# A change to a kernel

A Trainium2 kernel in raw Bass. Each change is traced through the code before it is run; then its result is given, and at the end why.

## The inputs

From the reference program:

~~~python
D_MODEL = 1024
BATCH = 1
SEQ = 256
DEPTH = 1
ROPE_THETA = 500000.0
NORM_EPS = 1e-6
BLOCK_Q = 128
MLA_HEADS = 8
MLA_NOPE_DIM = 64
MLA_ROPE_DIM = 32
MLA_QK_DIM = MLA_NOPE_DIM + MLA_ROPE_DIM
MLA_V_DIM = 64
MLA_Q_RANK = 384
MLA_KV_RANK = 256
MLA_WIDTH = MLA_HEADS * MLA_V_DIM
DIFF_HEADS = 4
DIFF_HEAD_DIM = 64
DIFF_V_DIM = 2 * DIFF_HEAD_DIM
DIFF_ROT_DIM = DIFF_HEAD_DIM // 4
DIFF_QK_WIDTH = DIFF_HEADS * 2 * DIFF_HEAD_DIM
DIFF_WIDTH = DIFF_HEADS * DIFF_V_DIM
N_BRANCHES = 2
IN_SIZES = (MLA_Q_RANK, MLA_KV_RANK, MLA_ROPE_DIM, DIFF_QK_WIDTH, DIFF_QK_WIDTH, DIFF_WIDTH, N_BRANCHES * D_MODEL)
IN_WIDTH = MLA_Q_RANK + MLA_KV_RANK + MLA_ROPE_DIM + 2 * DIFF_QK_WIDTH + DIFF_WIDTH + N_BRANCHES * D_MODEL
FFN_HIDDEN = ((-(-8 * D_MODEL // 3) + 255) // 256) * 256
GRID_W = 64
CTX_LEN = 256
D_MIX = D_MODEL
D_POOL = D_MIX // 2
POOL_WINDOWS = (2, 4, 8, 16)
POOL_GW = D_POOL // len(POOL_WINDOWS)
D_ATTN = D_MIX - D_POOL
NA_HEADS = 8
NA_KH_MAX = 8
def setup_inputs(seed=0):
    out = dict(first_inputs(seed))
    for name, value in second_inputs(seed + 1).items():
        if name != "x":
            out[name + "_2"] = value
    return out
def setup_inputs(seed=0):
    import zlib
    import numpy as np
    out = dict(_drawn_inputs(seed))
    spreads = {}
    factors = {'norm_mix_g': 2.706,
     'b_gate': 2.768,
     'mla_q_norm_g': 8.0,
     'mla_kv_norm_g': 8.0,
     'diff_lambda_k1': 8.0,
     'diff_lambda_q2': 8.0,
     'diff_subln_g': 5.108,
     'norm_ffn_g': 3.403,
     'ada_b_2': 4.395,
     'norm1_g_2': 4.705,
     'pool_scale_2': 2.796,
     'na_rpb_2': 8.0,
     'norm2_g_2': 8.6}
    for name, (base, spread) in spreads.items():
        noise = np.random.default_rng([zlib.crc32(name.encode()), seed]).standard_normal(out[name].shape)
        drawn = base * np.exp(spread * noise) if base else spread * noise
        out[name] = jnp.asarray(drawn.astype(out[name].dtype))
    for name, factor in factors.items():
        out[name] = (out[name] * factor).astype(out[name].dtype)
    return out
~~~

## The kernel

This version passes the check below. Parts that the changes do not touch are left out, as marked.

~~~python
import math
import numpy as np
import concourse.bass as bass
from concourse import mybir
from concourse.alu_op_type import AluOpType as ALU
F32 = mybir.dt.float32
F32R = mybir.dt.float32r
U32 = mybir.dt.uint32
I32 = mybir.dt.int32
ACT = mybir.ActivationFunctionType
AXX = mybir.AxisListType.X
P = 128
D = 1024
T = 256
NT = T // P
DC = D // P
EPS = 1e-6
THETA = 500000.0
MLA_H, NOPE, ROPE, MLA_V, Q_RANK, KV_RANK = 8, 64, 32, 64, 384, 256
MLA_QK = NOPE + ROPE
DIFF_H, DIFF_D, DIFF_ROT = 4, 64, 16
DIFF_V = 2 * DIFF_D
# ... lines 23 to 25 left out
NA_H, NA_D, GRID_W, NA_KW, NA_KH_MAX = 8, 64, 64, 16, 8
# ... lines 27 to 31 left out
LOWEST = -3.4e38
# ... lines 33 to 38 left out
N_COLS = _at
# ... lines 40 to 42 left out
N_CONST = K_FREQ + N_FREQ
RING_SLOTS = 5
BLOCK = 1024
SLOT = 2 * BLOCK
POOL_SHARE = dict(peer_uT_early=1, w_in2_ctx=1, w_gate=2, w_up=2, w_down=2, peer_wq=1)
# ... lines 48 to 55 left out
OFF = dict(
    gates_T=0, dq=4096, dk=5120, dv=6144, lat=7168, qm=8512, kv=10048, km=12096, lat_hi=13632, lat_lo=14912,
    qm_T=16192, km_T=18240, dq_T=20288, dk_T=21312, o_mla=22336, o_diff=23360,
    xres=24384, xs=26432, score_bufs=26432, prob_T=28480, rope_tmp=29504, rope=30016, small=30304, posi=30688, turns=30696,
# ... lines 60 to 68 left out
class Lane:
    def __init__(self, name, sem):
        self.name, self.sem, self.count, self.steps = name, sem, 0, []
    def __call__(self, issue, *after, signal=True):
        self.steps.append((issue, frozen(after), signal))
        self.count += signal
        return (self.sem, self.count) if signal else None
    def play(self, eng):
        passed = {}
        for issue, after, signal in self.steps:
            for tick in flat(after):
                sem, value = tick
                if passed.get(id(sem), 0) < value:
                    eng.wait_ge(sem, value)
                    passed[id(sem)] = value
            ins = issue(eng)
            if signal is True:
                ins.then_inc(self.sem, 1)
# ... lines 87 to 100 left out
        self.name, self.released = name, None
class Pair:
    def __init__(self, hi, lo):
        self.hi, self.lo = hi, lo
def build(nc, a, out, parked_x, parked_g2, parked_units):
    from contextlib import ExitStack
    ctx = ExitStack()
    with ctx:
        sem = lambda name: ctx.enter_context(nc.semaphore(name))
        def place(name, words, dt=F32, offset=None):
            o = OFF[name] if offset is None else offset
            return nc.alloc_sbuf_tensor_at("sb_" + name, [P, words], dt, offset=SBUF_BASE + 4 * o)[:, :]
        banks = [ctx.enter_context(nc.psum_tensor(f"bank{i}", [P, 512], F32)) for i in range(8)]
        const, cols, stat, pick_T = place("const", N_CONST), place("cols", N_COLS), place("stat", 490), place("pick_T", 3 * T)
        xres, posi = place("xres", NT * D), place("posi", NT, I32)
        pe, act, dve, pool, sp = (Lane(n, sem(f"{n}_done")) for n in ("pe", "act", "dve", "pool", "sp"))
        slot_sem = [sem(f"slot{i}_arrived") for i in range(RING_SLOTS)]
# ... lines 118 to 125 stand in the diff
            return w[r0:r0 + kc * P, c0:c0 + n].rearrange("(c p) n -> p c n", p=P)
        def plan_panel(name, rows, c0, n):
            step = 2 if n > UNIT else 4
            for k0 in range(0, rows // P, step):
                kc = min(step, rows // P - k0)
                plan.append((name, by_chunks(a[name.removesuffix("_ctx").removesuffix("_early")], k0 * P, kc, c0, n), kc, n, True))
        def plan_rows(name, r0):
            for c0 in (0, 512):
                plan.append((name, by_chunks(a[name], r0, 2, c0, 512), 2, 512, True))
        def plan_plain(name, src, kc, n):
            plan.append((name, src, kc, n, False))
        for c0 in (0, LAT // 2):
            plan_panel("w_in", D, c0, LAT // 2)
        for j in range(3):
            plan_panel("w_in", D, LAT + 512 * j, 512)
        for c0 in (0, 384):
            plan_panel("w_uq", Q_RANK, c0, 384)
        for c0 in (0, 512):
            plan_panel("w_ukv", KV_RANK, c0, 512)
        for j in range(8):
# ... lines 146 to 151 stand in the diff
        for u in range(FFN // UNIT):
            plan_panel("w_gate", D, UNIT * u, UNIT)
            plan_panel("w_up", D, UNIT * u, UNIT)
            if u:
                plan_rows("w_down", UNIT * (u - 1))
            if u == CTX_UNIT:
                plan_plain("ctx", a["ctx"].rearrange("(t p) d -> p t d", p=P), 2, D)
        plan_rows("w_down", FFN - UNIT)
        for j in (2, 3):
            plan_panel("w_in2_ctx", D, 512 * j, 512)
# ... lines 162 to 170 stand in the diff
            plan_panel("w_out2", D, 512 * j, 512)
        for j in range(8):
            plan_panel("peer_wq", D, UNIT * j, UNIT)
        N_UNITS = NKEYS * NKEYS // UNIT
        EARLY = SELECT_ORDER.count("E")
        V_LAG = HID_BUFS - 1
        order = [v for e in range(EARLY) for v in (EARLY + e, e)] + list(range(2 * EARLY, N_UNITS))
# ... lines 178 to 191 left out
        issued, taken, n_split = [], [0], [0]
        dram_ready = {}
        def issue(i):
            name, src, kc, n, split = plan[i]
            s = i % RING_SLOTS
            cut = lambda t: t[:, 0:kc * n].rearrange("p (c n) -> p c n", c=kc)
            blk = Block(name)
            before = issued[i - RING_SLOTS] if i >= RING_SLOTS else None
            dst = ring[s]["raw" if split else "full"]
            view = cut(dst) if len(src.shape) == 3 else dst[:, 0:n]
            blk.arrived = (slot_sem[s], 16 * (i // RING_SLOTS + 1))
            sp(lambda e: e.dma_start(view, src).then_inc(slot_sem[s], 16), before, dram_ready.get(name), signal=0)
            if split:
                w = kc * n
                raw, hi, lo = dst[:, 0:w], ring[s]["hi"][:, 0:w], ring[s]["lo"][:, 0:w]
                blk.hi_ready = act(lambda e: e.activation(hi, raw, ACT.Copy), blk.arrived)
                n_split[0] += 1
                lane = pool if n_split[0] % POOL_SHARE.get(name, 4) == 0 else dve
                blk.lo_ready = lane(lambda e: e.tensor_tensor(lo, raw, hi.bitcast(F32), ALU.subtract), blk.hi_ready, blk.arrived)
                blk.hi, blk.lo = cut(ring[s]["hi"]), cut(ring[s]["lo"])
            else:
                blk.view = cut(dst)
            issued.append(blk)
        def use(name, count=1):
            out_ = []
            for _ in range(count):
                i = taken[0]
                taken[0] += 1
                while len(issued) <= min(i + AHEAD, len(plan) - 1):
                    issue(len(issued))
                assert issued[i].name == name, (issued[i].name, name)
                out_.append(issued[i])
            return out_
        free = [(b, None) for b in banks]
        def take():
            return free.pop(0)
        def give(b, tick):
            free.append((b, tick))
# ... lines 230 to 235 left out
        def col(name, c, n=1):
            o, m = COLS[name]
            assert c + n <= m
            return cols[:, o + c:o + c + n]
        ident = const[:, K_IDENT:K_IDENT + P]
        ones = const[:, K_ONES:K_ONES + P]
        iota = const[:, K_IOTA:K_IOTA + P]
        mask = const[:, K_MASK:K_MASK + 2 * P]
        freq = const[:, K_FREQ:K_FREQ + N_FREQ]
# ... lines 245 to 248 left out
        def mm(dst, lhsT, rhs, start, stop, *after, signal=False, shared=False):
            return pe(lambda e: e.matmul(dst, lhsT, rhs, start=start, stop=stop, skip_group_check=shared), *after, signal=signal)
        def turn(dst, src, *after, signal=False):
            n = src.shape[0]
            return pe(lambda e: e.transpose(dst, src, ident[0:n, 0:n]), *after, signal=signal)
        def round_hi(hi, src, *after):
# ... lines 255 to 272 stand in the diff
        def run(steps):
            while True:
                try:
                    next(steps)
                except StopIteration as end:
                    return end.value
        def some_steps(steps, n):
            return [lambda: next(steps, None)] * n
        def inverse_rms(total, width, after):
            n = total.shape[1]
            mean, r = stat_col(n), stat_col(n)
            t0 = dve(lambda e: e.tensor_scalar(mean, total, 1.0 / width, EPS, ALU.mult, ALU.add), after)
            hb = half if n == 1 else half.to_broadcast([P, n])
            t1 = pool(lambda e: e.tensor_tensor(r, mean, hb, ALU.pow), t0, half_set)
            return r, t1
        def squares(src, junk, after, lane):
            total = stat_col()
            if lane is act:
                return total, act(lambda e: e.activation(junk, src, ACT.Square, accum_out=total), after)
            return total, dve(lambda e: e.tensor_tensor_reduce(junk, src, src, 1.0, 0.0, ALU.mult, ALU.add, total), after)
        shifted = place("shifted", 1024)
        shift_free = [None, None]
        def normed_T(*what, **more):
            return run(norm_steps(*what, **more))
        def norm_steps(src, dst, gain, shift, after, gain_ready, tmp_free=None):
# ... lines 298 to 304 stand in the diff
                else:
                    scaled.append(dve(lambda e, t=t, r=r: e.tensor_scalar(xs[:, t, :], src[:, t, :], r, None, ALU.mult), t1, t0))
            yield
            done = []
            for c2 in range(DC // 2):
                bank, was = take()
                for j in range(2):
                    for t in range(NT):
                        c = 2 * c2 + j
                        tk = turn(bank[:, j * T + t * P:j * T + (t + 1) * P], xs[:, t, c * P:(c + 1) * P],
                                  was, scaled, const_in, signal=(j == 1 and t == NT - 1))
                if shift is None:
# ... lines 317 to 326 left out
                else:
# ... lines 328 to 333 left out
                    give(bank, ev)
                    bv = by_chunk(buf)
                    hi_, lo_ = dst.hi[:, 2 * c2:2 * c2 + 2, :], dst.lo[:, 2 * c2:2 * c2 + 2, :]
                    t0 = dve(lambda e, hi_=hi_, bv=bv: e.tensor_copy(hi_, bv), ev)
                    lo = rest_lo(lo_, bv, hi_, t0)
# ... lines 339 to 344 stand in the diff
            ticks = [None] * NT
            for b in range(n_blk):
                blk = use(name)[0]
                k0, kb = 2 * b, min(2, kc - 2 * b)
                for t in range(NT):
                    bank, was = opened[t]
# ... lines 351 to 357 stand in the diff
                        ticks[t] = mm(bank[:, 0:n], x.hi[:, k0 + k, t * P:(t + 1) * P], blk.lo[:, k, :], False, b == n_blk - 1 and k == kb - 1,
                                      blk.lo_ready, signal=(k == kb - 1))
                blk.released = ticks[NT - 1]
                if b < n_blk - 1:
                    yield
            res = []
            for t in range(NT):
                bank, _ = opened[t]
                ev = evacuate(t, bank[:, 0:n], ticks[t])
# ... lines 367 to 369 left out
        def feature_steps(x, ready, kc, name, evacuate):
            bank, was = take()
            n_blk = (kc + 3) // 4
            for b in range(n_blk):
                blk = use(name)[0]
                k0, kb = 4 * b, min(4, kc - 4 * b)
                for j in range(2):
# ... lines 377 to 383 stand in the diff
                        tk = mm(bank[:, j * T:(j + 1) * T], blk.lo[:, k, j * P:(j + 1) * P], x.hi[:, k0 + k, :],
                                False, end and b == n_blk - 1, blk.lo_ready, signal=end, shared=True)
                blk.released = tk
                if b < n_blk - 1:
                    yield
# ... lines 389 to 391 left out
        def token_major(*panel):
            return run(token_steps(*panel))
        def feature_major(*panel):
            return run(feature_steps(*panel))
        def rows_onto(acc, hid, ready, name, first, last):
            for half_ in range(2):
                blk = use(name)[0]
                for t in range(NT):
                    bank, was = acc[2 * half_ + t]
# ... lines 401 to 404 left out
                for t in range(NT):
                    bank, _ = acc[2 * half_ + t]
# ... lines 407 to 417 left out
        def turned(src, dst_of, blocks_of_cols, ready, *after):
            ticks = []
            for i0 in range(0, len(blocks_of_cols), 2):
                group = blocks_of_cols[i0:i0 + 2]
                bank, was = take()
                for j, (c0, n) in enumerate(group):
                    for t in range(NT):
                        tk = turn(bank[0:n, j * T + t * P:j * T + (t + 1) * P], src[:, t, c0:c0 + n], was, ready, *after,
                                  signal=(j == len(group) - 1 and t == NT - 1))
                n = group[0][1]
                dst, got = dst_of(i0, len(group)), by_chunk(bank[0:n, 0:len(group) * T])
                if isinstance(dst, Pair):
                    t0 = round_hi(dst.hi, got, tk)
                    ev = rest_lo(dst.lo, got, dst.hi, t0, tk)
                    ticks.append([t0, ev])
                else:
                    ev = copy(dst[0:n], got, tk)
                    ticks.append(ev)
                give(bank, ev)
            return ticks
        def pair_view(x, i, n):
            return Pair(x.hi[:, i:i + n, :], x.lo[:, i:i + n, :])
        def pair(name, chunks_):
            hi, lo = (place(f"{name}_{w}", chunks_ * T, F32R) for w in ("hi", "lo"))
            return Pair(by_chunk(hi), by_chunk(lo))
# ... lines 443 to 447 left out
        def attention(items, ready, meanwhile=()):
# ... lines 449 to 453 left out
            for i in range(N + 3):
                if i < N:
# ... lines 456 to 464 left out
                    t1 = dve(lambda e, buf=buf, nmax=nmax: e.tensor_reduce(nmax, buf, AXX, ALU.max, negate=True), msk, stat_free[i % 4])
# ... lines 466 to 469 left out
                if i >= 2 and i - 2 < N:
                    it = items[i - 2]
                    kc = it["n"] // P
                    bank, was = take()
# ... lines 474 to 481 left out
                if i >= 3:
                    it = items[i - 3]
                    bank, was = take()
                    kc = it["n"] // P
                    for k in range(kc):
                        tk = mm(bank[:, 0:P], it["pt"][:, k * P:(k + 1) * P], it["values"][k], k == 0, k == kc - 1,
                                was, it["ptt"], it["values_ready"], signal=(k == kc - 1))
                    pt_free[(i - 3) % 2] = tk
                    ev = it["finish"](bank, it["inv"], [tk, it["invt"]])
                    stat_free[(i - 3) % 4] = ev
                    give(bank, ev)
                    out_ticks.append(ev)
                while meanwhile and run * (N + 1) < (i + 1) * steps:
# ... lines 495 to 500 stand in the diff
        rope_w = place("rope", 6 * nf)
        turns = place("turns", nf, I32)
        ang, red, tmp, sin_t, cos_t, nturn = (rope_w[:, i * nf:(i + 1) * nf] for i in range(6))
        tk = None
        for t in range(NT):
            tk = dve(lambda e, t=t: e.tensor_scalar(ang[:, t * N_FREQ:(t + 1) * N_FREQ], freq, posf[:, t:t + 1], None, ALU.mult),
# ... lines 507 to 511 left out
        tk = dve(lambda e: e.tensor_scalar(turns, ang, 1.0 / TWO_PI, None, ALU.mult), tk)
        tk = dve(lambda e: e.tensor_copy(nturn, turns), tk)
        tk = dve(lambda e: e.scalar_tensor_tensor(red, nturn, -c1, ang, ALU.mult, ALU.add), tk)
# ... lines 515 to 522 left out
        tk = wrap(red, tk)
        t_sin = act(lambda e: e.activation(sin_t, red, ACT.Sin), tk)
        tk = dve(lambda e: e.tensor_scalar(ang, red, math.pi / 2, None, ALU.add), tk)
        tk = wrap(ang, tk)
# ... lines 527 to 529 left out
        def rope(v, c0, heads, stride, half_n, f0, after):
            ticks = []
            for t in range(NT):
                w = v[:, t, 0:heads * stride].rearrange("p (h s) -> p h s", s=stride)
                x1, x2 = w[:, :, c0:c0 + half_n], w[:, :, c0 + half_n:c0 + 2 * half_n]
# ... lines 535 to 542 left out
                a1 = tt(tm[3], x1, si, ALU.mult)
                tt(x1, tm[0], tm[1], ALU.subtract, a1)
                rope_last[0] = tt(x2, tm[2], tm[3], ALU.add, a1)
                ticks.append(rope_last[0])
            return ticks
        lam_s, lam_e, lam_neg = stat_col(2), stat_col(2), stat_col()
        lam_junk = stat_col(DIFF_D)
        for i in range(2):
            tk = dve(lambda e, i=i: e.tensor_tensor_reduce(lam_junk, lam_rows[:, 2 * i * DIFF_D:(2 * i + 1) * DIFF_D],
                                                           lam_rows[:, (2 * i + 1) * DIFF_D:(2 * i + 2) * DIFF_D],
                                                           1.0, 0.0, ALU.mult, ALU.add, lam_s[:, i:i + 1]), (s_lam, 16), tk)
        tk = act(lambda e: e.activation(lam_e, lam_s, ACT.Exp), tk)
        tk = dve(lambda e: e.tensor_scalar(lam_neg, lam_e[:, 1:2], -LAMBDA_INIT, None, ALU.add), tk)
# ... lines 556 to 563 stand in the diff
            lat_ready.append(token_major(act_T, xn, DC, "w_in", LAT // 2, lambda t, p, tk, c0=c0: copy(lat[:, t, c0:c0 + LAT // 2], p, tk)))
        kpe = lat[:, :, Q_RANK + KV_RANK:LAT]
        t_kpe = rope(kpe, 0, 1, ROPE, HALF_M, 0, lat_ready)
        dq, dk, dv = (token_buf(n, 512) for n in ("dq", "dk", "dv"))
        km = token_buf("km", 768)
        lat_T = pair("lat", 5)
# ... lines 570 to 583 stand in the diff
                bank, was = take()
                for t in range(NT):
                    tk = turn(bank[:, t * P:(t + 1) * P], lat[:, t, c * P:(c + 1) * P], was, lat_scaled, signal=(t == NT - 1))
                g = cols[:, g0 + c:g0 + c + 1]
                t0 = act(lambda e, c=c, bank=bank, g=g: e.activation(lat_T.hi[:, c, :], bank[:, 0:T], ACT.Copy, scale=g), tk)
                ev = dve(lambda e, c=c, bank=bank, g=g: e.scalar_tensor_tensor(lat_T.lo[:, c, :], bank[:, 0:T], g, lat_T.hi[:, c, :].bitcast(F32),
                                                                               ALU.mult, ALU.subtract), t0, tk)
# ... lines 591 to 597 left out
        for c0 in (0, 384):
# ... lines 599 to 601 left out
        for c0 in (0, 512):
# ... lines 603 to 609 left out
        gates_T = by_chunk(place("gates_T", 4096))
# ... lines 611 to 621 left out
        for src, dst, blocks_, rdy in ((qm, qm_T, [(h * MLA_QK, MLA_QK) for h in range(MLA_H)], t_qm),
                                       (km, km_T, [(h * MLA_QK, MLA_QK) for h in range(MLA_H)], km_ready),
                                       (dq, dq_T, [(h * P, P) for h in range(DIFF_H)], t_dq),
                                       (dk, dk_T, [(h * P, P) for h in range(DIFF_H)], t_dk)):
            att_ready.append(turned(src, lambda i, n, dst=dst: dst[:, i:i + n, :], blocks_, rdy))
        o_mla, o_diff = token_buf("o_mla", 512), token_buf("o_diff", 512)
        items = []
# ... lines 629 to 645 left out
        for h in range(DIFF_H):
            for qb in range(NT):
                for comp in range(2):
                    vals = [dv[:, k, h * P:(h + 1) * P] for k in range(qb + 1)]
                    def fin(p, inv, after, h=h, qb=qb, comp=comp):
                        dst = o_diff[:, qb, h * P:(h + 1) * P]
# ... lines 652 to 656 left out
                        t1 = dve(lambda e: e.scalar_tensor_tensor(dst, o2_buf[i], lam_neg, dst, ALU.mult, ALU.add), t0, lam_ready, o1_tick[h, qb])
# ... lines 658 to 666 left out
        att_done = attention(items, [xn], some_steps(gate_panels(), 12))
        tot = stat_col(NT * DIFF_H)
        tks = []
        for t in range(NT):
            for h in range(DIFF_H):
                i = t * DIFF_H + h
                v = o_diff[:, t, h * P:(h + 1) * P]
                tks.append(dve(lambda e, v=v, i=i: e.tensor_tensor_reduce(rope_tmp[:, 256:384], v, v, 1.0, 0.0, ALU.mult, ALU.add, tot[:, i:i + 1]),
                               att_done, tks[-1:] if tks else None))
        r, t1 = inverse_rms(tot, DIFF_V, tks)
        t_r = dve(lambda e: e.tensor_scalar(r, r, 1.0 - LAMBDA_INIT, None, ALU.mult), t1)
        odn = []
        for t in range(NT):
            for h in range(DIFF_H):
                i = t * DIFF_H + h
                v = o_diff[:, t, h * P:(h + 1) * P]
                odn.append(dve(lambda e, v=v, i=i: e.scalar_tensor_tensor(v, v, r[:, i:i + 1], subln, ALU.mult, ALU.mult), t_r, (s_sub, 16)))
        oa_T, ob_T = pair("oa", 4), pair("ob", 4)
        blocks4 = [(c * P, P) for c in range(4)]
# ... lines 686 to 701 stand in the diff
        x2 = []
        for j in range(2):
            def ev(t, p, tk, j=j):
                v = xr[:, t, 512 * j:512 * (j + 1)]
                return dve(lambda e: e.tensor_tensor(v, p, v, ALU.add), tk, xn)
            x2.append(token_major(merged_T, merged_ready, DC, "w_out", 512, ev))
        hn = normed_T(xr, act_T, col("norm_ffn_g", 0, 8), None, x2, cols_in, tmp_free=att_done)
        ada = {"x": place("ada_x", 6 * D), "c": place("ada_c", 2 * D)}
        ada_tick = {}
        N_ADA, N_EARLY, HALF_C = 6 * D // 512 * 2, 6 * D // 512, DC // 2
        ada_bufs = [place(f"ada_w{i}", 2048, F32, o).rearrange("p (c n) -> p c n", n=512) for i, o in enumerate(OFF["ada_bufs"])]
        ada_was = [[att_done, oa_ready]] * 2 + [x2] * 3
        ada_used = {}
        def ada_slot(i):
            if i < N_EARLY:
# ... lines 717 to 719 left out
        def load_ada(i):
            b, nth, before = ada_slot(i)
            lane = sp if i < N_EARLY else pool
            lane(lambda e: e.dma_start(ada_bufs[b], by_chunks(a["ada_w"], i % 2 * 512, HALF_C, i // 2 * 512, 512)).then_inc(s_ada[b], 16),
               ada_used[before] if nth else ada_was[b], signal=0)
        def ada_steps(first, end, bufs):
            for i in range(first, end):
                b, nth, _ = ada_slot(i)
# ... lines 728 to 753 left out
        mcol = {n: mod[:, i * DC:(i + 1) * DC] for i, n in enumerate(("sh1", "sc1", "csh1", "csc1", "sh2", "sc2"))}
        mod_ready, grow_ready = {}, {}
        g1row, g2row = place("g1row", D), place("g2row", D)
        def summed(who, part):
            return [ada_tick[who, 2 * part], ada_tick[who, 2 * part + 1]]
        def mod_columns(name, who, part):
            tks = []
            for half_ in range(2):
                bank, was = take()
# ... lines 763 to 803 left out
        for u in range(n_units + 1):
            if u < n_units:
# ... lines 806 to 809 left out
                t1 = feature_major(act_T, hn, DC, "w_up", lambda p, tk, hr=hr: dve(lambda e: e.tensor_tensor(hr, p, hr, ALU.mult), tk, t0))
# ... lines 811 to 816 left out
            if u == CTX_UNIT:
# ... lines 818 to 821 left out
                ctx_blk.released = [(act.sem, act.count), (dve.sem, dve.count)]
# ... lines 823 to 825 left out
        for half_ in range(2):
            for t in range(NT):
                bank, _ = acc[2 * half_ + t]
# ... lines 829 to 832 left out
        zx, zc = token_buf("zx", 2048), token_buf("zc", 1024)
        zx_ready, zc_ready = {}, {}
        ada_done = list(ada_tick.values())
        def mixed(dst, c0, x, rdy, name, ready_by, j):
            def ev(t, p, tk):
                ready_by.setdefault(j, []).append(copy(dst[:, t, c0:c0 + 512], p, tk, ada_done, down_tick))
                return ready_by[j][-1]
            return token_steps(x, rdy, DC, name, 512, ev)
# ... lines 841 to 844 left out
        def final_norm(xv, junk, src_ready, gain_blk):
            ticks = []
            for t in range(NT):
                total, t0 = squares(xv[:, t, :], junk[:, t, :], src_ready, (act, dve)[t % 2])
                r, t1 = inverse_rms(total, D, t0)
# ... lines 850 to 855 left out
        sp(lambda e: e.dma_start(band, a["band"]).then_inc(s_band, 16), mod_ready["csh1"], mod_ready["csc1"], signal=0)
        sp(lambda e: e.dma_start(pool_w, a["pool_w"]).then_inc(s_pool_w, 16), ob_ready, signal=0)
        band = band.rearrange("p (k g t) -> p k g t", k=NT, g=4)
        panels = context_panels()
        for _ in range(3):
            next(panels)
        x4 = final_norm(xr, xs, [x3, hn, hc], use("norm_final_g")[0])
        run(panels)
        ada_was += [zc_ready[2] + zc_ready[3]] * ADA_LATE_BUFS
        for i in range(ADA_LATE_BUFS):
            load_ada(N_EARLY + i)
        ada_left = ada_steps(N_EARLY, N_ADA, ADA_LATE_BUFS)
        def ada_more(n):
            for _ in range(n):
# ... lines 870 to 882 stand in the diff
        bias_blk = {}
        for h in range(NA_H):
# ... lines 885 to 898 stand in the diff
                def fin(p, inv, after, h=h, qb=qb, lo=lo):
                    return act(lambda e: e.activation(attn[:, qb, h * 64:(h + 1) * 64], p[:, lo:lo + 64], ACT.Copy, scale=inv), after)
                o = h // 2 * P
                vals = [zx[:, k, 1536 + o:1536 + o + P] for k in range(NT)] + [zc[:, k, 512 + o:512 + o + P] for k in range(NT)]
                items.append(dict(n=2 * T, banks=2, scores=scores, masked=masked, values=vals, finish=fin, values_ready=[zx_ready[3], zc_ready[3]]))
        mix_T = act_T
        mix_ready = []
        pooled_T = by_chunk(place("pooled_T", 1024))
        def pooled_group(g):
            bank, was = take()
            for k in range(NT):
                tk = mm(bank[:, 0:T], zx[:, k, g * P:(g + 1) * P], band[:, k, g, :], k == 0, k == NT - 1,
                        was, zx_ready[0], (s_band, 16), signal=(k == NT - 1))
            ev = copy(pooled_T[:, g, :], bank[:, 0:T], tk, ada_done)
            give(bank, ev)
            bank2, was = take()
            tk = mm(bank2[:, 0:T], pool_w[:, g * P:(g + 1) * P], pooled_T[:, g, :], True, True, was, ev, (s_pool_w, 16), signal=True)
            t0 = act(lambda e: e.activation(mix_T.hi[:, g, :], bank2[:, 0:T], ACT.Copy, scale=col("pool_scale", g)), tk)
            ev = dve(lambda e: e.scalar_tensor_tensor(mix_T.lo[:, g, :], bank2[:, 0:T], col("pool_scale", g), mix_T.hi[:, g, :].bitcast(F32),
                                                      ALU.mult, ALU.subtract), t0, tk)
# ... lines 919 to 927 stand in the diff
                pooled_group(g)
                if g < 3:
                    ada_more(4)
                else:
                    run(ada_left)
                yield
            for m in (("sh2", "x", 3), ("sc2", "x", 4)):
                mod_columns(*m)
                yield
# ... lines 937 to 944 stand in the diff
            def ev(t, p, tk, j=j):
                c0 = 512 * j
                tmp_ = gated[:, t * 512:(t + 1) * 512]
                t0 = dve(lambda e: e.tensor_tensor(tmp_, p, g1row[:, c0:c0 + 512], ALU.mult), tk, grow_ready[2], attn_done, x5)
                v = xr[:, t, c0:c0 + 512]
                x5.append(pool(lambda e: e.tensor_tensor(v, tmp_, v, ALU.add), t0, hx))
                return t0
            token_major(mix_T, mix_ready, DC, "w_out2", 512, ev)
        sp(lambda e: e.dma_start(parked_x.rearrange("(t p) d -> p t d", p=P), xr).then_inc(s_park, 16), x5, signal=0)
        sp(lambda e: e.dma_start(parked_g2, g2row).then_inc(s_park, 16), grow_ready[5], signal=0)
        parked = (s_park, 32)
        dram_ready["parked_x"] = dram_ready["parked_g2"] = parked
        h2 = normed_T(xr, act_T, mcol["sc2"], mcol["sh2"], x5, [mod_ready["sc2"], mod_ready["sh2"]], tmp_free=attn_done)
        pq_T = by_chunk(place("pq_T", 4096))
        keys_T = place("keys_T", 2048)
        sp(lambda e: e.dma_start(keys_T, a["keys_T"]).then_inc(s_keys, 16), mix_ready, attn_done, signal=0)
        keys_in = (s_keys, 16)
        TW = 2 * NT
        s_all = place("s", 4096).rearrange("p (h g n) -> p h g n", h=PE_H, g=TW)
        s_work = place("s_work", 512).rearrange("p (g n) -> p g n", g=TW)
# ... lines 965 to 978 left out
        def top16(rows, after):
            for x, _, vals, _ in rows:
                t0 = dve(lambda e, x=x, vals=vals: e.max(vals[:, 0:8], x), after)
            for x, work, vals, _ in rows:
                t1 = dve(lambda e, x=x, work=work, vals=vals: e.match_replace(work, vals[:, 0:8], x, LOWEST), t0)
# ... lines 984 to 991 left out
        def score_head(h):
# ... lines 993 to 996 left out
            bank, was = take()
# ... lines 998 to 1011 left out
        def best_pairs(h):
# ... lines 1013 to 1017 left out
            t1 = dve(lambda e: e.tensor_scalar(ab[:, h, :, 1, :], ti, 15, None, ALU.bitwise_and), t0)
            sel["ab", h] = dve(lambda e: e.tensor_copy(abf[:, h], ab[:, h].rearrange("p t w k -> p (t w) k")), t1)
        def match_places(h, lane):
            v = eq[:, h % 2]
            t0 = dve(lambda e: e.tensor_tensor(v, abf[:, h].unsqueeze(3).to_broadcast([P, TW, TOPK, TOPK]),
# ... lines 1023 to 1030 left out
        def early_unit(e_):
# ... lines 1032 to 1035 left out
            sp(lambda e: e.dma_start(parked_units[e_], buf).then_inc(s_early[b], 16), t0, signal=0)
# ... lines 1037 to 1071 left out
        TG = 4
# ... lines 1073 to 1075 left out
        for q in range(T // TG):
            toks = slice(q * TG, (q + 1) * TG)
            bank, was = take()
            t0 = dve(lambda e, q=q, toks=toks: e.tensor_tensor(hot[q % HID_BUFS], iota.unsqueeze(1).unsqueeze(1).to_broadcast([P, 2, TG, P]),
# ... lines 1080 to 1092 left out
        for at in range(N_UNITS + V_LAG):
# ... lines 1094 to 1105 left out
            if at + 1 < N_UNITS and order[at + 1] < EARLY:
                i, u = (at + 1) % HID_BUFS, order[at + 1]
                sp(lambda e, i=i, u=u: e.dma_start(hid_raw[i], parked_units[u].rearrange("p (c t) -> p c t", t=T)).then_inc(s_hid[i], 16),
# ... lines 1109 to 1112 left out
        for half_ in range(2):
            for t in range(NT):
                bank, _ = acc[2 * half_ + t]
                tmp_ = Gw[:, (2 * half_ + t) * 512:(2 * half_ + t + 1) * 512]
                t0 = dve(lambda e, bank=bank, tmp_=tmp_, half_=half_: e.tensor_tensor(tmp_, bank[:, :], g2_blk.view[:, 0, half_ * 512:(half_ + 1) * 512], ALU.mult),
# ... lines 1118 to 1123 left out
        for t in range(NT):
            act(lambda e, t=t: e.dma_start(out.rearrange("(t p) d -> p t d", p=P)[:, t, :], x_blk.view[:, t, :]).then_inc(s_out, 16), done[t], signal=0)
        act(lambda e: e.wait_ge(s_out, 16 * NT), signal=0)
# ... lines 1127 to 1155 left out
        lo, hi = np.clip(t - w // 2, 0, T), np.clip(t + w // 2, 0, T)
# ... lines 1157 to 1163 left out
    c0 = np.clip(colm - NA_KW // 2, 0, GRID_W - NA_KW)
# ... lines 1165 to 1206 left out
~~~

## The check

Each version is built for the chip and then run in the instruction-level simulator with its race detector on. The run must end, and the outputs must be finite and agree with the reference within bounds. A version can fail by a data race, a semaphore race, a deadlock, NaN or inf, wrong values, a read of memory that it has not written, or a refusal by the build. The simulator fills memory that was never written with NaN and refuses most reads of bytes that still belong to an earlier tile.

## Change 1, to the kernel above

~~~diff
--- before.py
+++ after.py
@@ -118,8 +118,9 @@
         s_ada = [sem(f"ada{i}_arrived") for i in range(ADA_BUFS + ADA_LATE_BUFS)]
         s_early = [sem(f"early{i}_stored") for i in range(3)]
         s_hid = [sem(f"hid{i}_arrived") for i in range(HID_BUFS)]
-        s_x, s_const, s_cols, s_pos, s_lam, s_sub, s_park, s_keys, s_band, s_pool_w, s_out = (
-            sem(n) for n in ("x_arrived", "const_arrived", "cols_arrived", "pos_arrived", "lam_arrived",
+        s_x = [sem(f"x{t}_arrived") for t in range(NT)]
+        s_const, s_cols, s_pos, s_lam, s_sub, s_park, s_keys, s_band, s_pool_w, s_out = (
+            sem(n) for n in ("const_arrived", "cols_arrived", "pos_arrived", "lam_arrived",
                              "subln_arrived", "parked", "keys_arrived", "band_arrived", "pool_w_arrived", "out_stored"))
         plan = []
         def by_chunks(w, r0, kc, c0, n):
@@ -146,6 +147,7 @@
             plan_panel("w_in", D, LAT + 1536 + UNIT * j, UNIT)
         for j in range(4):
             plan_panel("w_b_mla", 512, UNIT * j, UNIT)
+        for j in range(4):
             plan_panel("w_b_diff", 512, UNIT * j, UNIT)
         for j in range(2):
             plan_panel("w_out", D, 512 * j, 512)
@@ -162,9 +164,13 @@
         plan.insert(len(plan) - 5, ("norm_final_g", a["norm_final_g"].partition_broadcast(P), 1, D, False))
         for j in (1, 2, 3):
             plan_panel("w_in2", D, 512 * j, 512)
-        plan_plain("na_bias", a["na_bias"][:, 0:SLOT], 1, SLOT)
+        def plan_bias(q):
+            plan_plain("na_bias", a["na_bias"][:, q * BLOCK:(q + 1) * BLOCK], 1, BLOCK)
+        plan_bias(0)
         plan_panel("w_in2", D, 0, 512)
-        plan_plain("na_bias", a["na_bias"][:, SLOT:2 * SLOT], 1, SLOT)
+        plan.insert(len(plan) - 1, ("na_bias", a["na_bias"][:, BLOCK:2 * BLOCK], 1, BLOCK, False))
+        plan_bias(2)
+        plan_bias(3)
         for name in ("ada_b_g1", "ada_b_g2"):
             plan_plain(name, a[name].partition_broadcast(P), 1, D)
         for j in range(2):
@@ -255,18 +261,18 @@
             return act(lambda e: e.activation(hi, src, ACT.Copy), *after)
         def rest_lo(lo, src, hi, *after):
             return dve(lambda e: e.tensor_tensor(lo, src, hi.bitcast(F32), ALU.subtract), *after)
-        sp(lambda e: e.dma_start(xres.rearrange("p (t d) -> p t d", t=NT),
-                                 a["x"].rearrange("(t p) d -> p t d", p=P)).then_inc(s_x, 16), signal=0)
-        x_in = (s_x, 16)
-        for dst, src, s in ((const, a["const"], s_const), (cols[:, 0:N_COLS], a["cols"], s_cols), (posi, a["pos"], s_pos)):
-            sp(lambda e, dst=dst, src=src, s=s: e.dma_start(dst, src).then_inc(s, 16), signal=0)
+        xr = xres.rearrange("p (t d) -> p t d", t=NT)
+        for t, lane in enumerate((sp, act)):
+            lane(lambda e, t=t: e.dma_start(xr[:, t, :], a["x"][t * P:(t + 1) * P, :]).then_inc(s_x[t], 16), signal=0)
+        x_in = [(s_x[t], 16) for t in range(NT)]
+        for lane, dst, src, s in ((sp, const, a["const"], s_const), (act, cols[:, 0:N_COLS], a["cols"], s_cols), (pool, posi, a["pos"], s_pos)):
+            lane(lambda e, dst=dst, src=src, s=s: e.dma_start(dst, src).then_inc(s, 16), signal=0)
         const_in, cols_in, pos_in = (s_const, 16), (s_cols, 16), (s_pos, 16)
         small = place("small", 384)
         lam_rows = small[:, 0:4 * DIFF_D]
         subln = small[:, 256:256 + DIFF_V]
-        sp(lambda e: e.dma_start(lam_rows, a["lam"].partition_broadcast(P)).then_inc(s_lam, 16), signal=0)
-        sp(lambda e: e.dma_start(subln, a["subln"].partition_broadcast(P)).then_inc(s_sub, 16), signal=0)
-        xr = xres.rearrange("p (t d) -> p t d", t=NT)
+        pool(lambda e: e.dma_start(lam_rows, a["lam"].partition_broadcast(P)).then_inc(s_lam, 16), signal=0)
+        pool(lambda e: e.dma_start(subln, a["subln"].partition_broadcast(P)).then_inc(s_sub, 16), signal=0)
         xs = token_buf("xs", D)
         half = stat_col()
         half_set = pool(lambda e: e.memset(half, -0.5))
@@ -298,7 +304,7 @@
             scaled = []
             for t in range(NT):
                 lane = (act, dve)[t % 2]
-                total, t0 = squares(src[:, t, :], xs[:, t, :], [after, tmp_free], lane)
+                total, t0 = squares(src[:, t, :], xs[:, t, :], [after[t] if isinstance(after, list) and len(after) == NT else after, tmp_free], lane)
                 r, t1 = inverse_rms(total, D, t0)
                 if lane is act:
                     scaled.append(act(lambda e, t=t, r=r: e.activation(xs[:, t, :], src[:, t, :], ACT.Copy, scale=r), t1, t0))
@@ -339,6 +345,8 @@
                     shift_free[c2 % 2] = lo
                 done.append([tk, lo])
             return done
+        def ready_at(ready, chunk, kc):
+            return ready[chunk // 2] if isinstance(ready, list) and len(ready) == DC // 2 and kc == DC else ready
         def token_steps(x, ready, kc, name, n, evacuate):
             opened = [take() for _ in range(NT)]
             n_blk = (kc + 1) // 2
@@ -351,7 +359,7 @@
                     for k in range(kb):
                         for part in (x.hi, x.lo):
                             mm(bank[:, 0:n], part[:, k0 + k, t * P:(t + 1) * P], blk.hi[:, k, :], b == 0 and k == 0 and part is x.hi, False,
-                               was, ready, blk.hi_ready)
+                               was, ready_at(ready, k0 + k, kc), blk.hi_ready)
                 for t in range(NT):
                     bank, was = opened[t]
                     for k in range(kb):
@@ -377,7 +385,7 @@
                     for k in range(kb):
                         for part in (x.hi, x.lo):
                             mm(bank[:, j * T:(j + 1) * T], blk.hi[:, k, j * P:(j + 1) * P], part[:, k0 + k, :],
-                               b == 0 and j == 0 and k == 0 and part is x.hi, False, was, ready, blk.hi_ready, shared=True)
+                               b == 0 and j == 0 and k == 0 and part is x.hi, False, was, ready_at(ready, k0 + k, kc), blk.hi_ready, shared=True)
                 for j in range(2):
                     for k in range(kb):
                         end = j == 1 and k == kb - 1
@@ -495,6 +503,8 @@
                     meanwhile.pop(0)()
                     run += 1
             return out_ticks
+        act_T = pair("act", DC)
+        xn = normed_T(xr, act_T, col("norm_mix_g", 0, 8), None, x_in, cols_in)
         posf = stat_col(NT)
         t_pos = dve(lambda e: e.tensor_copy(posf, posi), pos_in)
         nf = NT * N_FREQ
@@ -556,8 +566,6 @@
         lam_ready = dve(lambda e: e.tensor_tensor(lam_neg, lam_neg, lam_e[:, 0:1], ALU.subtract), tk)
         cs = stat_col(2 * DC)
         t_cs = act(lambda e: e.activation(cs, cols[:, COLS["c"][0]:COLS["c"][0] + 2 * DC], ACT.Silu), cols_in)
-        act_T = pair("act", DC)
-        xn = normed_T(xr, act_T, col("norm_mix_g", 0, 8), None, x_in, cols_in)
         lat = token_buf("lat", LAT)
         lat_ready = []
         for c0 in (0, LAT // 2):
@@ -570,14 +578,15 @@
         got = []
         for j, dst in enumerate((dq, dk, dv)):
             got.append(token_major(act_T, xn, DC, "w_in", 512, lambda t, p, tk, dst=dst: copy(dst[:, t, :], p, tk)))
-            if j:
+            if j == 0:
+                lat_scaled = []
+                for t in range(NT):
+                    for j2, (c0, n) in enumerate(((0, Q_RANK), (Q_RANK, KV_RANK))):
+                        total, t0 = squares(lat[:, t, c0:c0 + n], km[:, t, j2 * 384:j2 * 384 + n], lat_ready, (act, dve)[j2])
+                        r, t1 = inverse_rms(total, n, t0)
+                        lat_scaled.append(dve(lambda e, t=t, c0=c0, n=n, r=r: e.tensor_scalar(lat[:, t, c0:c0 + n], lat[:, t, c0:c0 + n], r, None, ALU.mult), t1, t0))
+            if j != 1:
                 continue
-            lat_scaled = []
-            for t in range(NT):
-                for j2, (c0, n) in enumerate(((0, Q_RANK), (Q_RANK, KV_RANK))):
-                    total, t0 = squares(lat[:, t, c0:c0 + n], km[:, t, j2 * 384:j2 * 384 + n], lat_ready, (act, dve)[j2])
-                    r, t1 = inverse_rms(total, n, t0)
-                    lat_scaled.append(dve(lambda e, t=t, c0=c0, n=n, r=r: e.tensor_scalar(lat[:, t, c0:c0 + n], lat[:, t, c0:c0 + n], r, None, ALU.mult), t1, t0))
             lat_T_ready = []
             g0 = COLS["q_norm_g"][0]
             for c in range(5):
@@ -686,16 +695,20 @@
         oa_ready = turned(o_mla, lambda i, n: pair_view(oa_T, i, n), blocks4, att_done)
         gates_ready = [act(lambda e, c=c: e.activation(gates_T[:, c, :], gates_T[:, c, :], ACT.Sigmoid, bias=col("b_gate", c)), gates_raw, cols_in)
                        for j in range(4) for c in (2 * j, 2 * j + 1, 8 + 2 * j, 9 + 2 * j)]
-        ob_ready = turned(o_diff, lambda i, n: pair_view(ob_T, i, n), blocks4, odn)
         merged = by_chunk(place("merged", 2048))
         merged_T = pair("merged", DC)
         merged_ready = []
-        for j in range(4):
-            m = merged[:, 2 * j:2 * j + 2, :]
-            ga, gb = gates_T[:, 2 * j:2 * j + 2, :], gates_T[:, 8 + 2 * j:10 + 2 * j, :]
-            ta = feature_major(oa_T, oa_ready, 4, "w_b_mla", lambda p, tk, m=m, ga=ga, j=j: dve(lambda e: e.tensor_tensor(m, p, ga, ALU.mult), tk, gates_ready[4 * j:4 * j + 4]))
+        ms = [merged[:, 2 * j:2 * j + 2, :] for j in range(4)]
+        gate_of = [(gates_T[:, 2 * j:2 * j + 2, :], gates_T[:, 8 + 2 * j:10 + 2 * j, :]) for j in range(4)]
+        first_part = []
+        for j, m in enumerate(ms):
+            first_part.append(feature_major(oa_T, oa_ready, 4, "w_b_mla", lambda p, tk, m=m, ga=gate_of[j][0], j=j: dve(
+                lambda e: e.tensor_tensor(m, p, ga, ALU.mult), tk, gates_ready[4 * j:4 * j + 4], att_done)))
+        ob_ready = turned(o_diff, lambda i, n: pair_view(ob_T, i, n), blocks4, odn)
+        for j, m in enumerate(ms):
+            gb = gate_of[j][1]
             tb = feature_major(ob_T, ob_ready, 4, "w_b_diff", lambda p, tk, gb=gb, j=j: dve(lambda e: e.tensor_tensor(gb, p, gb, ALU.mult), tk, gates_ready[4 * j:4 * j + 4]))
-            t1 = dve(lambda e, m=m, gb=gb: e.tensor_tensor(m, m, gb, ALU.add), ta, tb)
+            t1 = dve(lambda e, m=m, gb=gb: e.tensor_tensor(m, m, gb, ALU.add), first_part[j], tb)
             mv = pair_view(merged_T, 2 * j, 2)
             t2 = round_hi(mv.hi, m, t1)
             merged_ready.append([t2, rest_lo(mv.lo, m, mv.hi, t2, t1)])
@@ -870,13 +883,17 @@
                 next(ada_left)
         hx = normed_T(xr, act_T, mcol["sc1"], mcol["sh1"], x4, [mod_ready["sc1"], mod_ready["sh1"], down_tick], tmp_free=hc)
         q_T, k_T, kc_T = (by_chunk(place(n, 1024)) for n in ("q_T", "k_T", "kc_T"))
+        na_ready = []
+        def head_rows(src, c0, dst, rdy):
+            na_ready.append(turned(src, lambda i, n: dst[:, i:i + n, :], [(c0 + c * P, P) for c in range(4)], rdy))
+        head_rows(zc, 0, kc_T, zc_ready[2])
         for j in (1, 2, 3):
             for _ in mixed(zx, 512 * j, act_T, hx, "w_in2", zx_ready, j):
                 if j > 1:
                     ada_more(3)
-        na_ready = []
-        for src, c0, dst, rdy in ((zx, 512, q_T, zx_ready[1]), (zx, 1024, k_T, zx_ready[2]), (zc, 0, kc_T, zc_ready[2])):
-            na_ready.append(turned(src, lambda i, n, dst=dst: dst[:, i:i + n, :], [(c0 + c * P, P) for c in range(4)], rdy))
+            if j == 2:
+                head_rows(zx, 512, q_T, zx_ready[1])
+        head_rows(zx, 1024, k_T, zx_ready[2])
         attn = token_buf("attn", 512)
         items = []
         scale = NA_D ** -0.5
@@ -885,14 +902,14 @@
             for qb in range(NT):
                 lo = (h % 2) * 64
                 def scores(bank, after, h=h, qb=qb, lo=lo):
-                    if h % 4 == 0 and qb == 0:
-                        bias_blk[h // 4] = use("na_bias")[0]
+                    if h % 2 == 0 and qb == 0:
+                        bias_blk[h // 2] = use("na_bias")[0]
                     q = q_T[lo:lo + 64, h // 2, qb * P:(qb + 1) * P]
                     mm(bank[0][:, 0:T], q, k_T[lo:lo + 64, h // 2, :], True, True, after, na_ready)
                     return mm(bank[1][:, 0:T], q, kc_T[lo:lo + 64, h // 2, :], True, True, signal=True)
                 def masked(bank, buf, after, h=h, qb=qb):
-                    hb = bias_blk[h // 4]
-                    o = ((h % 4) * NT + qb) * T
+                    hb = bias_blk[h // 2]
+                    o = ((h % 2) * NT + qb) * T
                     t0 = dve(lambda e: e.scalar_tensor_tensor(buf[:, 0:T], bank[0][:, 0:T], scale, hb.view[:, 0, o:o + T], ALU.mult, ALU.add), after, hb.arrived)
                     hb.released = t0
                     return [t0, act(lambda e: e.activation(buf[:, T:2 * T], bank[1][:, 0:T], ACT.Copy, scale=scale), after)]
@@ -919,9 +936,11 @@
             give(bank2, ev)
             mix_ready.append([t0, ev])
         def beside():
-            for _ in mixed(zx, 0, act_T, hx, "w_in2", zx_ready, 0):
+            for i, _ in enumerate(mixed(zx, 0, act_T, hx, "w_in2", zx_ready, 0)):
                 ada_more(4)
                 yield
+                if i == 2:
+                    yield
             ada_more(4)
             yield
             for g in range(4):
@@ -937,8 +956,8 @@
             gate_row(2, g1row, "ada_b_g1")
             yield
             gate_row(5, g2row, "ada_b_g2")
-        attn_done = attention(items, [hx], some_steps(beside(), 12))
-        mix_ready.append(turned(attn, lambda i, n: pair_view(mix_T, 4 + i, n), blocks4, attn_done))
+        attn_done = attention(items, [hx], some_steps(beside(), 13))
+        mix_ready = [mix_ready[0:2], mix_ready[2:4]] + turned(attn, lambda i, n: pair_view(mix_T, 4 + i, n), blocks4, attn_done)
         x5 = []
         gated = place("gated", 1024)
         for j in range(2):
~~~

### Trace

1. Hunks in order.
 - `s_x` becomes two semaphores.
 - The plan for `w_b_mla` and `w_b_diff` is split into two loops.
 - `na_bias` goes from two SLOT pieces to four BLOCK pieces, with one inserted before the last `w_in2` block.
 - The input DMAs move to sp, act and pool.
 - `norm_steps` picks `after[t]` when `after` is a list of length NT.
 - `ready_at` is new and is used in both matmul step functions.
 - `act_T` and `xn` are computed earlier.
 - `lat_scaled` stays at j == 0, and the `lat_T` transposes after it move to j == 1.
 - The merge is split into `first_part` and a later `ob` part.
 - The `head_rows` turns are spread out.
 - Bias indexing becomes h // 2.
 - `beside` gets one more yield and 13 steps.
 - `mix_ready` is regrouped.

2. Input loads. `(s_x[t], 16)` is met by a single DMA per semaphore. The Trainium skill's DMA page says that only the full 16 means all data landed, and each of these semaphores has one DMA in flight. `a["x"][t*P:(t+1)*P, :]` is [128, 1024], equal to `xr[:, t, :]`. DMAs from act and pool are legal. `lam`, `subln`, `pos` and `cols` keep their own semaphores. Sound.

3. Plan against use around the merge. The plan has four `w_b_mla` panels, then four `w_b_diff` panels (512 rows, step 4, one block each). The code takes four `w_b_mla` in `first_part`, then four `w_b_diff`. The names agree. Does `first_part` write `merged` over bytes that `turned(o_diff, ...)` still reads on PE? The offset of `merged` is in the left-out OFF lines. The new `att_done` covers the attention accesses; the rest cannot be settled here.

4. Bias order. With p = bias 0, the plan is p: b0, p+1..p+3: w0, w1, w2, p+4: b1, p+5: w3, p+6: b2, p+7: b3, then `ada_b_g1` and `ada_b_g2`. Taking the hidden `steps` as the 13 entries, the loop condition is run * 17 < (i+1) * 13.
 - i=0 takes b0 in scores, then step 1 takes w0.
 - i=1 takes w1 and i=2 takes w2.
 - i=3: 51 < 52, so step 4 runs, which is the extra yield and takes no block.
 - i=4: item 4 (h=2, qb=0) takes b1; 68 < 65 is false.
 - i=5: step 5 takes w3.
 - i=8 takes b2 and i=12 takes b3.
 - Step 12 at i=14 takes g1 and step 13 at i=15 takes g2.

 The names match. The offset `((h % 2) * NT + qb) * T` reaches 768 + 256 = 1024, which is BLOCK.

5. Ring slot of w3. Block p+5 reuses the slot of p, so sp waits for b0's release, item 3's `t0` on dve. `use` calls `issue` AHEAD blocks early, and that places `blk.hi_ready = act(...)` in the in-order act lane. If AHEAD is 3, w3 is issued at i=1. Its act split then waits on item 3, while item 2's `masked` act copy stands behind it and dve's reduce for item 2 (`msk`) waits on that copy. That would be a cycle. With AHEAD at 1, w3 is issued at i=4 and nothing is stuck. AHEAD is on a left-out line, so this is a real possibility that stays unproved.

6. `after[t]` in `norm_steps`. Which callers pass a list of length NT = 2?
 - `x_in` is `[(s_x[0],16), (s_x[1],16)]`, indexed by token tile, which is right.
 - `x4` is `ticks` of `final_norm`, gathered per t, also right.
 - `x5` has four entries (two j, two t), so the whole list is used.
 - `normed_T(xr, act_T, col("norm_ffn_g", 0, 8), None, x2, cols_in, tmp_free=att_done)` passes `x2`, built by `for j in range(2): ... x2.append(token_major(...))`. Its length is also 2, but its index is j, the column half.

7. Following `x2`. Each entry is the result for one j, the evacuation ticks of `dve(... e.tensor_tensor(v, p, v, ALU.add), tk, xn)` with `v = xr[:, t, 512*j:512*(j+1)]`. For t=0 the lane is act, and the new wait is `after[0] = x2[0]`, the writes of columns 0..511. The instruction is `squares(src[:, 0, :], ...)`, which reads all 1024 columns of `xr[:, 0, :]`. Columns 512..1023 of tile 0 are written by dve in `x2[1]`, which is no longer waited for.

8. Does something else order act behind `x2[1]`? `tmp_free` is `att_done`, long past. The act lane before this point holds splits issued by `use`. Each waits for its arrival, hence for the release of the block five places earlier. During the last `w_out` block q, the newest issued is at most q+4, whose slot needs q-1 released. Even then only matmuls of an earlier block are waited for, never the final matmuls of q or the dve evacuation after them. Act and dve are separate engines and run unsynchronised except by semaphores, as the Trainium skill's architecture page says. The later `scaled` activation waits for t1 and t0, both derived from this unprotected square, so it adds no wait on `x2[1]` either.

9. Timing. `x2[0]` is done before the four blocks of j=1 finish on PE. Act can therefore read `xr[:, 0, 512:1024]` well before or during dve's in-place add. The sum of squares may use the pre-residual values. Tile t=1 is on dve and waits for `x2[1]`. dve has played `x2[0]` earlier and waited on nothing less, so that side is covered.

10. `ready_at`. `merged_ready` has four entries [t2, lo], one per two chunks, with kc = 8 = DC, so chunk // 2 is right. `xn`, `hn`, `hx` and `done` have four entries per c2. The new `mix_ready` is [groups 0,1], [groups 2,3], then two ticks from `turned` for chunks 4,5 and 6,7, which makes four. The `x.hi` times `blk.lo` matmuls follow on PE after the same chunks were waited for. `x.lo` is under the same tick lists. Closed.

11. `lat_scaled` at j == 0 writes its junk to `km[:, t, ...]` (12096 to 13632), clear of `dk` and `dv`. The transposes at j == 1 wait on `lat_scaled`. `head_rows` for `kc_T` waits on `zc_ready[2]`, and for `q_T` on `zx_ready[1]` after j=2. All are set beforehand.

12. Weighing. The unordered read of `xr[:, 0, 512:1024]` on act against the dve adds of `x2[1]` follows from printed lines and is met before the neighbourhood attention. The possible cycle of step 5 comes later and hangs on AHEAD. Wrong values would be a consequence of the same missing wait, but the race detector should speak first. The forecast is a data race on `xres` at the second norm.

Verdict before the run: it fails with a data race (chance of passing: 4 in 100).

### Result

The version failed with a data race.

~~~text
RaceCondition: Single-core race (core 0)
WRITE(sb_xres_53) without proper synchronization with prior op READ(sb_xres_53) which is Activation instruction #208, but this WRITE is only synchronized with Activation instructions through #207.
Prior Instruction I-1585 : ACT Activation wait:S[act_done]>=165 out=[dt.float32@sb_xs_76_set:[[2048, 128], [1, 1024]], dt.float32@sb_stat_51_set+142:[[490, 128], [1, 1]]] in=[dt.float32@sb_xres_53_set:[[2048, 128], [1, 1024]], 0, 1, 0] func=ActivationFunctionType.Square  update:S[act_done]++1
Current Instruction I-3679 : DVE TensorTensor wait:S[pe_done]>=212 out=[dt.float32@sb_xres_53_set+512:[[2048, 128], [1, 512]]] in=[dt.float32@bank3_set:[[512, 128], [1, 512]], dt.float32@sb_xres_53_set+512:[[2048, 128], [1, 512]]] op=AluOpType.add  update:S[dve_done]++1
~~~

## Trying a fix

Steps 6 to 8 found this fault: act's Square (#208, I-1585) reads all 1024 words of tile 0, while dve's `x2[1]` add (I-3679) writes words 512 to 1023. Wrapping the column-indexed `x2` restores both waits and keeps the printed callers indexed by tile.

~~~diff
--- before.py
+++ after.py
@@ -719,5 +719,5 @@
                 return dve(lambda e: e.tensor_tensor(v, p, v, ALU.add), tk, xn)
             x2.append(token_major(merged_T, merged_ready, DC, "w_out", 512, ev))
-        hn = normed_T(xr, act_T, col("norm_ffn_g", 0, 8), None, x2, cols_in, tmp_free=att_done)
+        hn = normed_T(xr, act_T, col("norm_ffn_g", 0, 8), None, [x2], cols_in, tmp_free=att_done)
         ada = {"x": place("ada_x", 6 * D), "c": place("ada_c", 2 * D)}
         ada_tick = {}
~~~

`[x2]` has length one, so each square takes the whole nested list and waits for both column halves. The waited adds precede the norm in program order, so no cycle arises here. `x_in` and `x4` stay indexed by tile, and `x5` has four entries. What remains is whatever the first race hid: a left-out caller with a two-entry list, the placement of `merged`, or the possible `AHEAD` cycle of step 5. Chance of passing: 77 in 100.

The patched version deadlocked.

~~~text
DeadlockException: Deadlock detected!
simulate(): machine quiescent with 19 timeline(s) still parked — deadlock:
  Core 0: ACT waits for SP, SP waits for DVE, DVE waits for ACT.
  Core 0: ACT is stuck at I-1896 (Activation, kernel.py:213): slo
~~~

### A second try, on top of the first

The first race is gone; the run now reaches a deadlock that it hid. The message, cut after `slo`, gives ACT waiting for SP, SP for DVE and DVE for ACT, at I-1896 on line 213, the `blk.hi_ready` split. Step 5 described this cycle. In change 1 the `plan.insert` puts bias 1 before the last `w_in2` block, which makes that split block the fifth after bias 0, in its slot. Its load waits for item 3's `t0` on DVE. `use` issues it early, likely while items 0 to 2 are being written, so later act work that DVE needs stands behind the split. The fifth block after bias 0 must be plain. Bias 1 fits there if all four `w_in2` blocks are taken by item 3; the spare yield then belongs after them, which leaves the later steps at their items.

~~~diff
--- before.py
+++ after.py
@@ -169,5 +169,5 @@
         plan_bias(0)
         plan_panel("w_in2", D, 0, 512)
-        plan.insert(len(plan) - 1, ("na_bias", a["na_bias"][:, BLOCK:2 * BLOCK], 1, BLOCK, False))
+        plan_bias(1)
         plan_bias(2)
         plan_bias(3)
@@ -937,10 +937,9 @@
             mix_ready.append([t0, ev])
         def beside():
-            for i, _ in enumerate(mixed(zx, 0, act_T, hx, "w_in2", zx_ready, 0)):
+            for _ in mixed(zx, 0, act_T, hx, "w_in2", zx_ready, 0):
                 ada_more(4)
                 yield
-                if i == 2:
-                    yield
             ada_more(4)
+            yield
             yield
             for g in range(4):
~~~

Step 4 runs at i=3, since 51 < 52, and takes the last `w_in2` block; bias 1 follows at i=4. Step 5, at i=5, is now the empty one, so `ada_b_g1` and `ada_b_g2` stay at i=14 and i=15. Bias 0's slot passes to plain bias 1, which only sp waits for. Bias 1's slot passes to the first `w_out2` block, issued after item 7. The remaining risks are `AHEAD` and faults further on. Chance of passing: 80 in 100.

The patched version passed the check.

The run confirms that both reported faults are gone; `AHEAD` stayed a guess, the deadlock message names the line of the split but not its block, and no chip ran it. Both parts cure. `[x2]` orders more than needed: tile 0's square also waits for tile 1's adds, as it did before the change. Bias 1 loses its earlier place. "must be plain" is too strong: a split issued behind item 3 is safe. "which only sp waits for" is false of bias 1's arrival: dve waits for `hb.arrived`.

## Why change 1 failed

Two rules decide. From the Trainium skill's architecture overview: engines run in parallel and are ordered only by semaphores. Before the change `norm_steps` waited for the whole of `x2`, so both column halves were written before either tile was squared.

The second rule is that each lane plays its steps in order, so a step that waits holds everything behind it. A split of a ring block may be put on act only when the last use of the block five places earlier needs nothing that stands behind that split. Before the change the fifth block after the first `na_bias` piece was the second piece. It is plain, so its load held sp but put no split on act.

A chip is exposed to the first fault too: act can sum squares of values from before the residual add. The size of the error was not run.

The trace in hindsight. The forecast of a data race was right. Steps 6 and 7 decided it by asking what index each list of length two carries, and step 8 rightly found no other order before the Square. The last sentence of step 8 is false: `t1` comes from `inverse_rms`, whose `mean` step is played on dve behind the `x2[1]` adds, so the `scaled` activation is ordered after them and only the Square is exposed. Recounted: 16 items give `run * 17 < (i+1) * 13`, step 4 at i=3 (51 < 52), none at i=4 (68 against 65), step 13 at i=15 (204 < 208).

Step 3 left the offset of `merged` open and step 4 took the hidden `steps` as 13. Step 5 rested on the unseen `AHEAD` and left its cycle unproved. The race report could not settle it, but the first try's run ended in a deadlock of that shape, and the patched version, which moves bias 1, ran to its end. So step 12 was right to place the cycle later, behind the race. A possible hang that a trace leaves open deserves its own repair, or at least its own check, once the first fault is mended.

To carry over. When a helper starts to pick `after[t]` by a list's length, list every caller whose list has that length and check that its index is the token tile, not a column half. When blocks of a ring are reordered, recount which block inherits each slot, and whether its split on an in-order lane can stand ahead of work that the old block's release needs.
